# A change to a kernel

A Trainium2 kernel in Tile. Each change is traced through the code before it is run; then its result is given, and at the end why.

## The inputs

From the reference program:

~~~python
D_MODEL = 1024
BATCH = 1
SEQ = 512
DEPTH = 2
N_EVEN = (DEPTH + 1) // 2
N_ODD = DEPTH // 2
Q_BLOCK = 128
RMS_EPS = 1e-6
NEG_INF = -1e30
FOX_HEADS = 8
FOX_HEAD_DIM = 64
FOX_WIDTH = FOX_HEADS * FOX_HEAD_DIM
FORGET_BIAS_MEAN = 3.0
MLA_HEADS = 8
MLA_NOPE_DIM = 64
MLA_ROPE_DIM = 32
MLA_V_DIM = 64
MLA_Q_RANK = 384
MLA_KV_RANK = 256
ROPE_THETA = 10000.0
EVEN_IN_WIDTH = 3 * FOX_WIDTH + FOX_HEADS + MLA_Q_RANK + MLA_KV_RANK + MLA_ROPE_DIM
EVEN_MIX_WIDTH = FOX_WIDTH + MLA_HEADS * MLA_V_DIM
DIFF_HEADS = 8
DIFF_HEAD_DIM = 64
DIFF_V_DIM = 2 * DIFF_HEAD_DIM
ODD_IN_WIDTH = 4 * DIFF_HEADS * DIFF_HEAD_DIM + DIFF_HEADS * DIFF_V_DIM
ODD_MIX_WIDTH = DIFF_HEADS * DIFF_V_DIM
D_FF = 2816
CONV_WIDTH = 3
DEPTH_2 = 1
N_MIXERS = 2
DN_HEAD_DIM = 128
DN_HEADS = D_MODEL // DN_HEAD_DIM
DN_WIDTH = DN_HEADS * DN_HEAD_DIM
DN_CONV = 4
DN_CHUNK = 64
DN_IN = 4 * DN_WIDTH + 2 * DN_HEADS
SWA_HEAD_DIM = 64
SWA_HEADS = D_MODEL // SWA_HEAD_DIM
WINDOW = 128
def setup_inputs(seed=0):
    out = dict(first_inputs(seed))
    for name, value in second_inputs(seed + 1).items():
        if name != "x":
            out[name + "_2"] = value
    return out
def setup_inputs(seed=0):
    import zlib
    import numpy as np
    out = dict(_drawn_inputs(seed))
    spreads = {}
    factors = {'odd_lambda_k1': 2.72,
     'ffn_conv_b': 3.096,
     'norm_mix_2': 6.371,
     'norm_mlp_2': 18.443,
     'norm_final_2': 8.071,
     'dn_norm_w_2': 23.086}
    for name, (base, spread) in spreads.items():
        noise = np.random.default_rng([zlib.crc32(name.encode()), seed]).standard_normal(out[name].shape)
        drawn = base * np.exp(spread * noise) if base else spread * noise
        out[name] = jnp.asarray(drawn.astype(out[name].dtype))
    for name, factor in factors.items():
        out[name] = (out[name] * factor).astype(out[name].dtype)
    return out
~~~

## The kernel

This version passes the check below. Parts that the changes do not touch are left out, as marked.

~~~python
import math
from contextlib import ExitStack, contextmanager
from functools import partial
import numpy as np
import concourse.bass as bass
import concourse.tile as tile
from concourse import mybir
F32 = mybir.dt.float32
F32R = mybir.dt.float32r
BF16 = mybir.dt.bfloat16
U8 = mybir.dt.uint8
AF = mybir.ActivationFunctionType
ALU = mybir.AluOpType
AX = mybir.AxisListType
PSUM = bass.MemoryType.PSUM
S = 512
D = 1024
P = 128
NT = S // P
KC = D // P
EPS = 1e-6
NEG = -1e30
# ... lines 23 to 28 stand in the diff
EF = 2, 1, 2, 2, 1, 2, 2, 2, 2
EF0 = 3, 1, 1, 2, 1, 2, 2, 2, 2
LAMBDA_INIT = 0.8 - 0.6 * math.exp(-0.3 * 1)
class Out:
    def __init__(self, K, act, nk, wsrc):
        self.K, self.act, self.nk, self.wsrc = K, act, nk, wsrc
        self.banks, self.ws, self.done = {}, {}, set()
    def bank(self, h, t):
        pair = h, t // 2
        if pair not in self.banks:
            self.banks[pair] = [self.K.ps("abcd"[2 * h + t // 2], "o") for _ in range(2)]
        return self.banks[pair][t % 2]
    def weight(self, k, eng=None):
        if k not in self.ws:
            self.ws[k] = self.K.wtile(self.wsrc(k), eng=eng)
        return self.ws[k]
    def mm(self, k, t, h):
        if (k, t, h) in self.done:
            return
        self.done.add((k, t, h))
# ... lines 49 to 54 stand in the diff
    def __init__(self, nc, tc, a, ctx):
        self.nc, self.tc, self.a = nc, tc, a
        pool = lambda name, **kw: ctx.enter_context(tc.tile_pool(name=name, bufs=1, **kw))
        self.const = pool("const")
        self.hp = pool("hp")
        self.wp = pool("wp")
        self.small = pool("small")
        self.psum = pool("psum", space=PSUM)
        self.ident = self.const.tile([P, P], F32, name="ident")
        nc.gpsimd.dma_start(self.ident, a["cst_ident"])
        self.eps = self.const.tile([P, 1], F32, name="eps")
        nc.vector.memset(self.eps, EPS)
        self.one = self.const.tile([P, 1], F32, name="one")
        nc.vector.memset(self.one, 1.0)
        self.mhalf = self.const.tile([P, 1], F32, name="mhalf")
        nc.vector.memset(self.mhalf, -0.5)
        self.dram = pool("dram", space=bass.MemoryType.DRAM)
        self.open_x()
        ctx.callback(self.close_x)
        self.lnexp()
        self.hT = None
    def open_x(self):
        self.xp = self.tc.alloc_tile_pool(name="xp", bufs=1, side="right", reuse_waits="tile")
        self.sp = self.xp
        self.x = self.xp.tile([P, NT, D], F32, name="x")
    def close_x(self):
        self.xp.release()
    def spill_x(self):
        self.xd = self.dram.tile([P, NT * D], F32, name="xd")
        self.nc.sync.dma_start(self.xd, self.x.rearrange("p t d -> p (t d)"))
        self.close_x()
    def reload_x(self):
        self.open_x()
        for t in range(NT):
            self.nc.sync.dma_start(self.x[:, t, :], self.xd[:, t * D:(t + 1) * D])
    def pool(self, name, **kw):
        return self.tc.tile_pool(name=name, bufs=1, reuse_waits="tile", **kw)
    def pad(self, pool, nbytes):
        pool.tile([P, nbytes // 4], F32, name=f"pad{nbytes}")
    def ps(self, tag, name="ps"):
        return self.psum.tile([P, 512], F32, tag=tag, name=name, bufs=2)
    def scr(self, name="scr"):
        return self.sp.tile([P, D], F32, tag="scr", name=name, bufs=3)
    def halves(self, name):
        scr = self.scr(name)
        return scr[:, 0:512], scr[:, 512:]
    def junk(self):
        return self.sp.tile([P, D], BF16, tag="junk", name="junk")
# ... lines 103 to 107 left out
    def sm(self, shape, name, bufs=2):
        return self.small.tile(shape, F32, tag=name, name=name, bufs=bufs)
    def gain(self, row, n=D):
        g = self.sp.tile([P, D], F32, tag="gain", name="gain", bufs=2)
        self.nc.sync.dma_start(g[:, :n], row.partition_broadcast(P))
        return g
    def split(self, hi, lo, src, eng=None):
        i = self.nc.scalar.copy(hi, src)
        return i.ins, (eng or self.nc.vector).tensor_tensor(lo, src, hi.bitcast(F32), ALU.subtract).ins
    def wload(self, src, n=1024):
        raw = self.wp.tile([P, 1024], F32, tag="raw", name="raw", bufs=2)
        self.nc.sync.dma_start(raw[:, :n], src)
        return raw
    def wtile(self, src, n=1024, eng=None):
        return self.wsplit(self.wload(src, n), n, eng)
    def wsplit(self, raw, n=1024, eng=None):
        parts, lo = self.wsteps(raw, n, eng)
        lo()
        return parts
    def wsteps(self, raw, n=1024, eng=None):
        hi = self.wp.tile([P, 1024], F32R, tag="whi", name="whi", bufs=4)
        lo = self.wp.tile([P, 1024], F32R, tag="wlo", name="wlo", bufs=4)
        self.nc.scalar.copy(hi[:, :n], raw[:, :n])
        return (hi, lo), lambda: (eng or self.nc.vector).tensor_tensor(lo[:, :n], raw[:, :n], hi.bitcast(F32)[:, :n], ALU.subtract)
    def mm3(self, out, lhs, rhs, start, stop, **kw):
        mm = self.nc.tensor.matmul
        mm(out, lhs[0], rhs[0], start=start, stop=False, **kw)
        mm(out, lhs[0], rhs[1], start=False, stop=False, **kw)
        return mm(out, lhs[1], rhs[0], start=False, stop=stop, **kw)
    def lnexp(self):
        self.tc.keep_in_program_order(self.nc.scalar.preload_act_table_set("natural_log_exp_and_others"))
    def rstd(self, ss, n, name="rstd"):
        nc = self.nc
        w = int(ss.shape[1])
        u = self.sm([P, w], name + "u")
        r = self.sm([P, w], name + "r")
        nc.vector.tensor_scalar(u, ss, 1.0 / n, EPS, ALU.mult, ALU.add)
        nc.gpsimd.tensor_tensor(r, u, self.mhalf.to_broadcast([P, w]), ALU.pow)
        return r
    def new_hT(self):
        hi = self.hp.tile([P, KC, S], F32R, tag="hhi", name="hhi")
        lo = self.hp.tile([P, KC, S], F32R, tag="hlo", name="hlo")
        self.hT = (hi, lo)
    def scale(self, t):
# ... lines 152 to 158 stand in the diff
        gain = self.gain(self.a["g_pre"][i])
        st = {}
        def scale(t):
            st[t] = self.scale(t)
        def mul(t):
            scr = self.scr("nrm")
            nc.vector.scalar_tensor_tensor(scr, self.x[:, t, :], st[t], gain, ALU.mult, ALU.mult)
# ... lines 166 to 172 stand in the diff
        def parts(t):
            for half in range(2):
                view = st[t][half].rearrange("p (j q) -> p j q", j=4)
                sl = (slice(None), slice(half * 4, half * 4 + 4), slice(t * P, (t + 1) * P))
                self.split(hi[sl], lo[sl], view)
        return scale, mul, turn, parts
    def postnorm_add(self, gain_row):
        nc = self.nc
        gain = self.gain(gain_row)
        st = {}
        def scale(t, ps):
            sq = self.junk()
            ss = self.sm([P, 2], "po_ss")
            for h in range(2):
                nc.scalar.activation(sq[:, h * 512:(h + 1) * 512], ps[h], AF.Square, accum_out=ss[:, h:h + 1])
            sum_ = self.sm([P, 1], "po_st")
            nc.vector.tensor_tensor(sum_, ss[:, 0:1], ss[:, 1:2], ALU.add)
            st[t] = self.rstd(sum_, D, "po_r"), self.scr("post")
        def mul(t, ps):
            scr = st[t][1]
            for h in range(2):
                c = slice(h * 512, (h + 1) * 512)
                nc.vector.tensor_tensor(scr[:, c], ps[h], gain[:, c], ALU.mult)
        def add(t, ps):
            r, scr = st[t]
            nc.vector.scalar_tensor_tensor(self.x[:, t, :], scr, r, self.x[:, t, :], ALU.mult, ALU.add)
        return scale, mul, add
    def plain_add(self):
        def nothing(t, ps):
            pass
        def add(t, ps):
            for h in range(2):
                c = slice(h * 512, (h + 1) * 512)
                self.nc.vector.tensor_tensor(self.x[:, t, c], ps[h], self.x[:, t, c], ALU.add)
        return nothing, nothing, add
    def proj_A(self, ps, w, M, nk, rhs, cols=slice(0, S), woff=0):
        for k in range(nk):
            self.step_A(ps, w, M, nk, rhs, k, cols, woff)
    def step_A(self, ps, w, M, nk, rhs, k, cols, woff=0):
        sl = slice(woff + k * M, woff + (k + 1) * M)
        self.mm3(ps[:M, cols], (w[0][:, sl], w[1][:, sl]), (rhs[0][:, k, cols], rhs[1][:, k, cols]),
                 k == 0, k == nk - 1)
    def proj_B(self, ps, t, ws, kper, N, lhs, ks=None, nk=KC):
# ... lines 216 to 221 left out
    def proj_out(self, out, finish, nxt=None, tail=4):
# ... lines 223 to 236 left out
        order = [(k, h) for k in range(body, nk) for h in range(2)]
        def block(t, i0=0, i1=2 * tail):
            for k, h in order[i0:i1]:
                out.mm(k, t, h)
        banks = lambda t: (out.bank(0, t), out.bank(1, t))
# ... lines 242 to 252 left out
        i, (srcs, run) = nxt
        f_scale, f_mul, f_add = (lambda t, f=f: f(t, banks(t)) for f in finish)
        E = mybir.EngineType
        scale, mul, turn, parts = self.prenorm(i)
        ws2 = []
        def weight(eng=None):
            if len(ws2) < len(srcs):
                ws2.append(self.wtile(*srcs[len(ws2)], eng=eng))
        with self.tc.manual_schedule(engines={E.PE, E.Activation, E.DVE}):
# ... lines 262 to 295 left out
            steps = run(ws2)
# ... lines 297 to 305 left out
    def transpose_P(self, PT, Pt, qb, name, copy=None):
# ... lines 307 to 312 left out
        src = pt[:, :n * P].rearrange("p (k q) -> p k q", k=n)
        copy = copy or (nc.vector.tensor_copy if qb % 2 else nc.scalar.copy)
        copy(dst, src)
    def head_pair(self, pp, score, v, vcol):
        nc = self.nc
        mm = nc.tensor.matmul
        PTs = [pp.tile([P, NT, S], F32, tag="PT", name="PT", bufs=2) for _ in range(2)]
        st = {}
# ... lines 321 to 339 left out
        def turn(qb, j):
            self.transpose_P(PTs[j], st[qb, j][0], qb, "ptr", nc.scalar.copy)
        po = []
        def pv():
# ... lines 344 to 360 left out
                mla = wo.tile([P, 4, S], F32R, name="mhi"), wo.tile([P, 4, S], F32R, name="mlo")
# ... lines 362 to 365 left out
    def _even_attention(self, pp, fox, oT, out):
        nc, a = self.nc, self.a
        hT = self.hT
        mm = nc.tensor.matmul
# ... lines 370 to 398 left out
        ps = self.ps("c", "kr")
# ... lines 400 to 405 left out
        nc.scalar.activation(e, e, AF.Exp, scale=-1.0)
        nc.scalar.activation(e, e, AF.Ln, bias=self.one[G, :])
# ... lines 408 to 427 left out
        E = mybir.EngineType
        rr = [(slice(64 * j, 64 * j + 64), slice(64 - 64 * j, 128 - 64 * j)) for j in range(2)]
        ws, w_lo = {}, {}
        def w_hi(name, src, n=1024, eng=None):
            ws[name], w_lo[name] = self.wsteps(self.wload(src, n), n, eng)
        def weight(name, src, n=1024, eng=None):
            w_hi(name, src, n, eng)
            w_lo[name]()
        def fox_project(i):
# ... lines 437 to 439 left out
            steps = [(1, lambda n=n, k=k, ps=ps: self.step_A(ps, ws[n, i], P, KC, hT, k, slice(0, S)))
# ... lines 441 to 461 left out
        def compress(c0, n, name, nw, cost):
            W = n * P
            kper = KC // nw
            steps = []
            turns = []
            def block(t):
                st = {}
                def step(k):
                    if k == 0:
                        st["ps"] = self.ps("c", "c")
                    self.proj_B(st["ps"], t, [ws[name, i] for i in range(nw)], kper, W, hT, [k])
                def stat():
                    ss = self.sm([P, 1], "c_ss")
                    nc.scalar.activation(self.junk()[:, 0:W], st["ps"][:, 0:W], AF.Square, accum_out=ss)
                    st["r"] = self.rstd(ss, W, "c_r")
                def norm():
                    st["c"] = self.scr("c")
                    nc.vector.scalar_tensor_tensor(st["c"][:, 0:W], st["ps"][:, 0:W], st["r"], gq[:, c0 * P:c0 * P + W], ALU.mult, ALU.mult)
                def turn():
                    st["pt"] = pt = self.ps("b", "ct")
                    for j in range(n):
                        nc.tensor.transpose(pt[:, j * P:(j + 1) * P], st["c"][:, j * P:(j + 1) * P], self.ident)
                def put():
                    sl = (slice(None), slice(c0, c0 + n), slice(t * P, (t + 1) * P))
                    self.split(cT[0][sl], cT[1][sl], st["pt"][:, :W].rearrange("p (j q) -> p j q", j=n))
                return [(cost, partial(step, k)) for k in range(KC)], stat, norm, turn, put
            return [block(t) for t in range(NT)]
        def flat(blocks, late=None):
            steps, rest = [], list(late or [])
# ... lines 491 to 509 left out
        class Head2:
            def __init__(h, i):
                h.i = i
                h.q, h.k = queries[i % 2], keys[i % 2]
                h.pq = {}
# ... lines 515 to 541 left out
        for c, step in steps:
# ... lines 543 to 545 left out
        for step in splits[1:]:
            step()
        pv_ = out_ = nothing
        with self.tc.manual_schedule(engines={E.PE, E.Activation, E.DVE}):
            for i in range(4):
                scores, divide, turn, pv, po = self.head_pair(pp, score, fv, 128 * i)
# ... lines 552 to 633 left out
        steps, late = flat(compress(0, 3, "cq", 4, 0.75), late[3:])
        for c, step in steps:
# ... lines 636 to 653 left out
        nxt = Head2(1)
# ... lines 655 to 657 left out
        with self.tc.manual_schedule(engines={E.PE, E.Activation, E.DVE}):
            for i in range(4):
                scores, divide, turn, pv, po = self.head_pair(pp, h.score, mv, 128 * i)
# ... lines 661 to 715 left out
                h, nxt = nxt, then
# ... lines 717 to 735 left out
    def _odd_attention(self, pp, ohi, olo, out):
        nc, a = self.nc, self.a
        hT = self.hT
        mm = nc.tensor.matmul
# ... lines 740 to 768 left out
        ws, w_lo = {}, [nothing] * 20
# ... lines 770 to 774 left out
        def project(h):
# ... lines 776 to 779 left out
            steps = [lambda i=i, k=k, ps=ps: self.step_A(ps, ws[2 * h + i], P, KC, hT, k, slice(0, S))
# ... lines 781 to 794 left out
        def attend(h):
            qs, ks = heads[h]
            bias = biases[h % 2]
# ... lines 798 to 829 left out
            def pv(qb):
# ... lines 831 to 846 left out
            def scale():
                r = st["r"]
                st["o"] = o = pp.tile([P, NT, P], F32, tag="o", name="o", bufs=1)
                nc.vector.tensor_tensor(o, po3, r.unsqueeze(2).to_broadcast([P, NT, P]), ALU.mult)
# ... lines 851 to 859 left out
        E = mybir.EngineType
# ... lines 861 to 865 left out
        for step in fills + splits:
# ... lines 867 to 871 left out
        with self.tc.manual_schedule(engines={E.PE, E.Activation, E.DVE}):
            pv_, norm_, scale_, turn_, lo_ = [nothing] * 5
            for h in range(8):
                scores, combine, turn_P, pv, norm, scale, turn_o, o_lo = attend(h)
# ... lines 876 to 945 left out
    def head_A(self, srcs):
        def run(ws):
            pss = [self.ps("ac"[i % 2], "head") for i in range(len(ws))]
            self.head = ws, pss
            return [partial(self.step_A, ps, w, P, KC, self.hT, k, slice(0, 256)) for w, ps in zip(ws, pss) for k in range(KC)]
        return [(src, 1024) for src in srcs], run
    def head_rest(self):
        ws, pss = self.head
        for w, ps in zip(ws, pss):
            self.proj_A(ps, w, P, KC, self.hT, slice(256, 512))
        return pss
    def head_B(self, srcs):
        def run(ws):
            pss = [self.ps("c", "headb") for t in range(2)]
            self.head = ws, pss
            return [partial(self.proj_B, pss[t], t, ws, 2, 512, self.hT, (k,)) for k in range(KC) for t in range(2)]
        return [(src, 1024) for src in srcs], run
    def head_block(self, t, ws=None):
        if ws is None and t < 2:
            return self.head[1][t]
        ps = self.ps("c", "tok")
        self.proj_B(ps, t, ws or self.head[0], 2, 512, self.hT)
        return ps
    def dn_head(self):
        w = self.a["dn_wqkv"]
        def run(ws):
            pss = [self.ps("acac"[i], "head") for i in range(4)]
            self.head = ws, pss
            return [partial(self.step_A, pss[i], ws[i], P if i else 40, KC, self.hT, k, slice(0, 256))
                    for i in range(4) for k in range(KC)]
        return [(self.a["dn_wba"], 8 * 40)] + [(w[i], 1024) for i in (1, 0, 4)], run
    def dn_head_rest(self, i):
        ws, pss = self.head
        self.proj_A(pss[i], ws[i], P if i else 40, KC, self.hT, slice(256, 512))
        return pss[i]
    def ffn_head(self, l):
        return self.head_A([self.a["ff_wup"][l, i] for i in range(4)])
    def mlp_head(self):
# ... lines 984 to 1013 stand in the diff
        with self.pool("dn_o") as op_:
            self.pad(op_, 384)
            wq = [op_.tile([P, 8, 4, 64], F32, tag=f"wq{t}", name=f"wq{t}") for t in range(NT)]
            new_parts = lambda t: op_.tile([P, 2, 8, P], F32R, tag=f"wq{t}", name=f"gp{t}")
            nw = op_.tile([P, 1], F32, name="dnw")
            nc.sync.dma_start(nw, a["dn_nw"])
            with self.pool("dn") as pp, self.smalls(pp):
                hd = [dict(h=h, wq=[w[:, h] for w in wq]) for h in range(8)]
                with self.pool("dn_t") as tp:
                    st = {}
# ... lines 1024 to 1031 left out
                    for _ in gates:
# ... lines 1033 to 1039 left out
                    for d in hd:
                        self._dn_v(tp, pp, st, d)
                        for _ in range(4):
                            next(solve, None)
                    for _ in solve:
# ... lines 1045 to 1048 left out
            self.proj_out(out, self.plain_add(), nxt)
    def _dn_tail(self, sp, pp, st, hd, new_parts, nw):
        nc, a = self.nc, self.a
        wz = lambda half: [self.wtile(a["dn_wz"][4 * half + i]) for i in range(4)]
# ... lines 1053 to 1062 left out
        for half in range(2):
# ... lines 1064 to 1076 left out
        with self.tc.manual_schedule(engines={mybir.EngineType.PE}):
# ... lines 1078 to 1114 left out
    def _dn_gates(self, tp, pp, st):
        nc, a = self.nc, self.a
        mm = nc.tensor.matmul
# ... lines 1118 to 1120 left out
        raw = tp.tile([P, 2, S], F32, tag="qk", name="dcst", bufs=2)
# ... lines 1122 to 1126 left out
        st["Z"] = [pp.tile([P, NT, 64], F32, name=f"Z{i}") for i in range(4)]
# ... lines 1128 to 1131 left out
        st["half"] = pp.tile([P, 2], F32, name="half")
        nc.vector.tensor_copy(st["half"], raw[:, 0, 322:324])
# ... lines 1134 to 1141 left out
        st["cw"] = pp.tile([P, 24, 4], F32, name="dcw")
# ... lines 1143 to 1145 left out
        ps = self.dn_head_rest(0)
# ... lines 1147 to 1153 left out
        def sm(name):
            return pp.tile([P, NT, 8], F32, name=name)
# ... lines 1156 to 1179 left out
        pg = self.ps("a", "gc")
# ... lines 1181 to 1190 left out
            nc.gpsimd.tensor_scalar(egm[:, :, c, :], eg, st["half"][:, c:c + 1], None, ALU.mult)
# ... lines 1192 to 1209 left out
        st.update(nlb=nlb, gc=gc, kd=kd, gl=gl, egm=egm, rows=rows, erows=erows)
    def _dn_conv(self, st, h, i, c):
        nc, cw = self.nc, st["cw"]
# ... lines 1213 to 1227 left out
        mm = nc.tensor.matmul
# ... lines 1229 to 1278 left out
    def _dn_v(self, tp, pp, st, d):
# ... lines 1280 to 1283 left out
        pv = self.ps("a", "vt")
# ... lines 1285 to 1288 left out
    def _dn_solve(self, tp, st):
# ... lines 1290 to 1295 left out
        A = tp.tile([n, 32, 32], F32, tag="A", name="A")
        V = tp.tile([n, 32, 32], F32, tag="V", name="V")
        nd = st["nd"]
        for b in range(4):
            src = bass.AP(tensor=nd.tensor, offset=nd.offset + 32 * b * 2048 + 32 * (b % 2), ap=[[64, 32], [2048, 32], [1, 32]])
# ... lines 1301 to 1316 left out
    def _dn_post(self, tp, pp, st, d):
        nc = self.nc
        mm = nc.tensor.matmul
        h, N = d["h"], d["N"]
        v3 = lambda ap: ap.rearrange("p (t d) -> p t d", t=NT)
        Z = st["Z"][h % 4]
# ... lines 1323 to 1335 left out
        py = self.ps("b", "Y")
# ... lines 1337 to 1354 left out
    def _dn_scan(self, pp, st, heads, grp):
        nc = self.nc
        mm = nc.tensor.matmul
# ... lines 1358 to 1361 left out
        for c in range(8):
# ... lines 1363 to 1365 left out
            p1 = self.ps(tag, "ws")
# ... lines 1367 to 1379 left out
            for i in range(4):
                mm(p1[ro, i * P:(i + 1) * P], heads[i]["attn"][r, t, :], dv(i), start=state is None and i == 0, stop=i == 3,
                   skip_group_check=True)
# ... lines 1383 to 1395 left out
        for step in self._dn_z_steps(sp, t, ws, z, 0):
            step()
        return z[0]
    def _dn_z_steps(self, sp, t, ws, z, key):
        got = []
        def step(k):
            if k == 0:
                got.append(self.ps("c", "z"))
            self.proj_B(got[0], t, ws, 2, 512, self.hT, (k,))
            if k == KC - 1:
                z[key] = sp.tile([P, 4, P], F32, tag="z", name="z", bufs=6)
                self.nc.scalar.activation(z[key], got[0].rearrange("p (h d) -> p h d", h=4), AF.Silu)
        return [partial(step, k) for k in range(KC)]
    def _dn_norm(self, sp, st, t, half):
        nc = self.nc
        hs = slice(4 * half, 4 * half + 4)
        junk = sp.tile([P, 4, P], F32, tag="junk", name="zj", bufs=2)
        nc.scalar.activation(junk, st["u"][:, t, hs, :], AF.Square)
        ss = self.sm([P, 4], "dz_ss", 2)
        nc.vector.tensor_reduce(ss, junk, axis=AX.X, op=ALU.add)
        nc.gpsimd.tensor_tensor(ss, ss, st["rq2"][:, t, hs], ALU.mult)
        nc.gpsimd.tensor_scalar(ss, ss, 1.0 / P, EPS, ALU.mult, ALU.add)
        r = self.sm([P, 4], "dz_r", 2)
# ... lines 1419 to 1421 left out
    def _dn_parts(self, st, t, half, z, r, gp, nw):
        nc = self.nc
        hs = slice(4 * half, 4 * half + 4)
        uv = st["u"][:, t, hs, :]
        nc.vector.tensor_tensor(z, z, r.unsqueeze(2).to_broadcast([P, 4, P]), ALU.mult)
        (nc.gpsimd if t < NT - 1 else nc.vector).tensor_tensor(uv, uv, z, ALU.mult)
        pt = self.ps("b", "ozt")
        for j in range(4):
            nc.tensor.transpose(pt[:, j * P:(j + 1) * P], uv[:, j, :], self.ident)
        pv = pt.rearrange("p (j s) -> p j s", j=4)
        hi, lo = gp[:, 0, hs, :], gp[:, 1, hs, :]
        nc.scalar.mul(hi, pv, nw)
        nc.vector.scalar_tensor_tensor(lo, pv, nw, hi.bitcast(F32), ALU.mult, ALU.subtract)
    def seven(self, q):
        nc = self.nc
        nc.vector.tensor_tensor(q[:, 2], q[:, 1], q[:, 7], ALU.subtract)
# ... lines 1438 to 1480 stand in the diff
            self.pad(pp, 384)
            def put(ps, t, h, sign):
                c = self.x[:, t, h * 512:h * 512 + 512]
                nc.vector.tensor_tensor(c, c, ps, ALU.add if sign > 0 else ALU.subtract)
            def up(part, j):
                if part == 0 and j < 2:
                    pss = first[2 * j:2 * j + 2]
                else:
                    pss = [self.ps("ab"[i], "up") for i in range(2)]
                    for i, ps in enumerate(pss):
                        self.proj_A(ps, self.wtile(a["ml_wup"][part * 8 + 2 * j + i]), P, KC, self.hT)
                q = pp.tile([P, 8, 256], F32, tag="q", name="q", bufs=1)
                for i, ps in enumerate(pss):
                    r = q[:, 0:2] if i else q[:, 6:8]
                    nc.scalar.activation(r, ps.rearrange("p (h s) -> p h s", h=2), AF.Relu)
                    nc.vector.tensor_tensor(r, r, r, ALU.mult)
                self.seven(q)
                return q
# ... lines 1499 to 1515 stand in the diff
        load = lambda t: nc.sync.dma_start(K.x[:, t, :], a["x"][t * P:(t + 1) * P, :])
        load(0)
        scale, mul, turn, parts = K.prenorm(0)
        E = mybir.EngineType
        with tc.manual_schedule(engines={E.PE, E.DVE, E.Activation}):
            scale(0)
            mul(0)
            ws = [K.wtile(a["ev_wv"][0])]
            load(1)
            turn(0)
            parts(0)
            scale(1)
            mul(1)
            ps = K.ps("c", "headb")
            K.proj_B(ps, 0, ws, 2, 512, K.hT, range(0, 2))
            ws.append(K.wtile(a["ev_wv"][1]))
            turn(1)
            parts(1)
            K.proj_B(ps, 0, ws, 2, 512, K.hT, range(2, 4))
            for i in range(2, 4):
                ws.append(K.wtile(a["ev_wv"][i]))
                K.proj_B(ps, 0, ws, 2, 512, K.hT, range(2 * i, 2 * i + 2))
        for t in range(2, NT):
            load(t)
            scale(t)
            mul(t)
        K.head = ws, [ps, K.ps("c", "headb")]
        K.proj_B(K.head[1][1], 1, ws, 2, 512, K.hT)
        for t in range(2, NT):
            turn(t)
            parts(t)
        K.even_mixer(a["g_post"][0], (1, K.ffn_head(0)))
        K.conv_ffn(0, a["g_post"][1], (2, K.head_B([a["od_wv"][i] for i in range(4)])))
        K.odd_mixer(a["g_post"][2], (3, K.ffn_head(1)))
        K.conv_ffn(1, a["g_post"][3], (4, K.dn_head()))
        K.deltanet((5, K.mlp_head()))
        gf = K.gain(a["g_pre"][6])
        def final(ps, t, last, sign):
            y, sq = K.scr("y"), K.junk()
            ss = K.sm([P, 2], "fin_ss")
# ... lines 1556 to 1578 left out
def pack_quarters(w):
    g = w.shape[0] // (4 * P)
    return w.reshape(g, 2, 2, P, 2, 512).transpose(0, 2, 4, 3, 1, 5).reshape(g, 4, P, 1024)
def consts():
# ... lines 1583 to 1600 left out
    same = blk[:, None] == blk[None, :]
    half = lambda b: np.repeat((blk == b).astype(np.float32)[:, None], P, 1)
# ... lines 1603 to 1620 left out
def pack(inp):
# ... lines 1622 to 1625 left out
    a["g_pre"] = np.stack([mp[0], fp[0], mp[1], fp[1], g["norm_mix_2"][0], g["norm_mlp_2"][0], g["norm_final_2"]])
    a["g_post"] = np.stack([mo[0], fo[0], mo[1], fo[1]])
    w = g["even_w_in"][0]
    r = np.arange
    sw = lambda base: np.concatenate([base + r(16, 32), base + r(16)])
    kr = 1544 + 640
    a["ev_wv"] = pack_B(w[:, 1024:1536], 2)
    a["ev_wkr"] = pack_A(w, np.concatenate([kr + r(32), sw(kr), 1536 + r(8)]))
    a["ev_wqk"] = np.stack([pack_A(w, (512 * (j % 2) + 128 * (j // 2)) + r(128)) for j in range(8)])
    a["ev_wcq"] = pack_B(w[:, 1544:1544 + 384], 2)
    a["ev_wckv"] = pack_B(w[:, 1928:1928 + 256], 4)
    a["ev_cnorm"] = np.concatenate([g["even_q_norm"][0], g["even_kv_norm"][0]])
    a["ev_bf"] = g["even_b_forget"][0].reshape(8, 1)
    uq, ukv = g["even_w_uq"][0], g["even_w_ukv"][0]
    a["ev_wuv"] = pack_B(ukv.reshape(256, 8, 128)[:, :, 64:].reshape(256, 512), 2)[0]
    t = []
    for i in range(4):
        parts = [pack_A(uq, np.concatenate([96 * h + r(96), sw(96 * h + 64)])) for h in (2 * i, 2 * i + 1)]
        kn = ukv.reshape(256, 8, 128)[:, 2 * i:2 * i + 2, :64].reshape(256, 128)
        t.append(np.concatenate(parts + [pack_A(kn, r(128))], 1))
    a["ev_wuqk"] = np.stack(t)
    a["ev_wout"] = g["even_w_out"][0].reshape(8, P, D)
    w = g["odd_w_in"][0]
    a["od_wqk"] = np.stack([pack_A(w, 1024 * (j % 2) + 128 * (j // 2) + r(128)) for j in range(16)])
    a["od_wv"] = np.concatenate([pack_B(w[:, 2048:2560], 2), pack_B(w[:, 2560:3072], 2)])
    a["od_lam"] = np.stack([g["odd_lambda_q1"][0], g["odd_lambda_k1"][0], g["odd_lambda_q2"][0], g["odd_lambda_k2"][0]])
    a["od_subln"] = g["odd_subln"][0].reshape(P, 1)
    a["od_wout"] = g["odd_w_out"][0].reshape(8, P, D)
    up = g["ffn_w_up"]
    a["ff_wup"] = np.stack([np.stack([pack_A(up[l], (DFF * (j % 2) + 128 * (j // 2)) + r(128)) for j in range(2 * NFF)])
# ... lines 1656 to 1662 stand in the diff
    ba[:, 0:8], ba[:, 32:40] = w[:, 4096:4104], w[:, 4104:4112]
    a["dn_wba"] = pack_A(ba, r(40))
    a["dn_wz"] = np.concatenate([pack_B(w[:, 3072:3584], 2), pack_B(w[:, 3584:4096], 2)])
    a["dn_conv"] = g["dn_conv_w_2"][0].reshape(4, 24, P).transpose(2, 1, 0)
    a["dn_gv"] = np.stack([g["dn_a_log_2"][0], g["dn_dt_bias_2"][0]])
    a["dn_nw"] = g["dn_norm_w_2"][0].reshape(P, 1)
    a["dn_wout"] = g["dn_w_out_2"][0].reshape(8, P, D)
    up = g["mlp_w_up_2"][0]
    a["ml_wup"] = np.stack([pack_A(up, 128 * j + r(128)) for j in range(32)])
    a["ml_wdown"] = pack_quarters(g["mlp_w_down_2"][0]).reshape(4, 2, 4, P, 1024)
    return {k: np.ascontiguousarray(v) for k, v in a.items()}
def kernel(**inputs):
# ... lines 1675 to 1678 left out
    a = {k: nc.dram_tensor("in_" + k, v.shape, mybir.dt.from_np(v.dtype), kind="ExternalInput").ap() for k, v in arrays.items()}
    a["out"] = nc.dram_tensor("out_0", (S, D), F32, kind="ExternalOutput").ap()
# ... lines 1681 to 1683 left out
    return r.results[0]["out_0"].reshape(1, S, D)
~~~

## The check

Each version is built for the chip and then run in the instruction-level simulator with its race detector on. The run must end, and the outputs must be finite and agree with the reference within bounds. A version can fail by a data race, a semaphore race, a deadlock, NaN or inf, wrong values, a read of memory that it has not written, or a refusal by the build. The simulator fills memory that was never written with NaN and refuses most reads of bytes that still belong to an earlier tile. Tile gives a tile its slot at its first write; tiles of one tag take their slots in the order in which the code first writes them, while other ready work may be reordered; a deadlock over slots is found when the kernel is built. The race detector takes semaphore waits and drains, with what follows from them, as order. Queue order serves between TensorE's matmuls and transposes, except in the row-tile case below; on another engine it does not order a compute instruction's write after an earlier compute instruction's read, whatever the distance. It also counts as data races, when nothing orders them, two engines on one PSUM bank and 32-partition quadrant, reads included; two matmuls from different row tiles of one tiling mode into one bank and quadrant; and two Pool instructions in which different Q7 cores both read or both write the same 16 partitions, the cores being counted from each operand's start partition. A wait on an engine's compute instruction covers its earlier compute instructions. Most reads of SBUF or PSUM bytes last written under another tensor's name are refused, padding included.

## Change 1, to the kernel above

~~~diff
--- before.py
+++ after.py
@@ -23,6 +23,7 @@
 DFF = 2816
 NFF = DFF // P
 DFF2 = 4096
+FPARTS = 3, 4, 4
 SPLIT = 8
 KA = 2
 FA, FB, FC, FD, FE = 6, 1, 1, 2, 1
@@ -49,6 +50,51 @@
         whi, wlo = self.weight(k)
         c = slice(h * 512, (h + 1) * 512)
         self.K.mm3(self.bank(h, t), self.act(k, t), (whi[:, c], wlo[:, c]), k == 0, k == self.nk - 1)
+class Seven:
+    PLAN = [(6, (0,), "X", 0, 0, 1), (2, (0, 1), "Z", 1, 1, -1), (0, (2,), "Y", 0, 0, 1), (3, (0, 3), "X", 0, 1, -1),
+            (5, (3,), "Z", 0, 1, -1), (4, (1, 3), "X", 1, 1, -1), (1, (0, 2), "X", 1, 0, 1)]
+    TAGS = {"X": "c", "Y": "a", "Z": "d"}
+    def __init__(self, K, pool, srcs):
+        self.K, self.srcs, self.A = K, srcs, []
+        self.banks, self.ws = {}, {}
+        self.raws = [[pool.tile([P, 1024], F32, tag="quarter", name="quarter", bufs=8) for _ in range(4)] for _ in srcs]
+    def load(self, g):
+        for raw, src in zip(self.raws[g], self.srcs[g]):
+            self.K.nc.sync.dma_start(raw[:, :src.shape[-1]], src)
+    def weights(self, i, eng=None):
+        if i > 6 or i in self.ws:
+            return
+        quarter, *others = self.PLAN[i][1]
+        for other in others:
+            for r, src in zip(self.raws, self.srcs):
+                self.K.nc.gpsimd.dma_start(r[quarter][:, :src[other].shape[-1]], src[other], accum_op=ALU.add)
+        self.ws[i] = [self.K.wsplit(r[quarter], src[quarter].shape[-1], eng) for r, src in zip(self.raws, self.srcs)]
+    def mm(self, i, j, b):
+        slot, _, bank = self.PLAN[i][:3]
+        if bank not in self.banks:
+            self.banks[bank] = [i] + [self.K.ps(self.TAGS[bank], bank) for _ in range(2)]
+        first = self.banks[bank][0] == i and j == 0
+        k, c = slice(b * P, b * P + P), slice(j % 2 * 512, j % 2 * 512 + 512)
+        w, (hi, lo) = self.ws[i][j // 2], self.A[j]
+        self.K.mm3(self.banks[bank][1 + b], (hi[:, slot, k], lo[:, slot, k]), (w[0][:, c], w[1][:, c]),
+                   first, j == len(self.A) - 1, skip_group_check=True)
+    def block(self, i, b):
+        for j in range(len(self.A)):
+            self.mm(i, j, b)
+    def sums(self, i, b):
+        _, _, bank, half, h, sign = self.PLAN[i]
+        return self.banks[bank][1 + b], 2 * half + b, h, sign
+    def run(self, i0, i1, put, done=None):
+        self.weights(i0)
+        for i in range(i0, i1):
+            self.weights(i + 1)
+            order = [(j, b) for j in range(len(self.A)) for b in range(2)]
+            if i > 3:
+                order.sort(key=lambda jb: jb[1])
+            for j, b in order:
+                self.mm(i, j, b)
+            for b in range(2):
+                (done if done and i in (4, 6) else put)(*self.sums(i, b))
 def parts(hi, lo):
     return lambda k, t: (hi[:, k, t * P:(t + 1) * P], lo[:, k, t * P:(t + 1) * P])
 class Kern:
@@ -152,7 +198,7 @@
         ss = self.sm([P, 1], "pn_ss")
         self.nc.scalar.activation(self.junk(), self.x[:, t, :], AF.Square, accum_out=ss)
         return self.rstd(ss, D, "pn_r")
-    def prenorm(self, i):
+    def prenorm(self, i, first="ac"):
         nc = self.nc
         self.new_hT()
         hi, lo = self.hT
@@ -166,7 +212,7 @@
             st[t] = scr
         def turn(t):
             scr = st[t]
-            st[t] = [self.ps(("ac" if t < 2 else "bd")[half], "pn_t") for half in range(2)]
+            st[t] = [self.ps((first if t < 2 else "bd")[half], "pn_t") for half in range(2)]
             for c in range(KC):
                 j = c % 4
                 nc.tensor.transpose(st[t][c // 4][:, j * P:(j + 1) * P], scr[:, c * P:(c + 1) * P], self.ident)
@@ -984,30 +1030,151 @@
         return self.head_A([self.a["ml_wup"][i] for i in range(4)])
     def conv_ffn(self, l, gain_post, nxt):
         nc, a = self.nc, self.a
+        xd = self.dram.tile([P, NT, D], F32, name=f"xf{l}")
+        for t in range(NT):
+            nc.sync.dma_start(xd[:, t, :], self.x[:, t, :])
         with self.pool(f"ff{l}") as pp:
             cw = pp.tile([P, NFF, 4], F32, name="cw")
             nc.sync.dma_start(cw, a["ff_conv"][l])
-            self.pad(pp, 32 + 256 * l)
-            ahi = pp.tile([P, NFF, S], F32R, name="ahi")
-            alo = pp.tile([P, NFF, S], F32R, name="alo")
-            for j in range(NFF):
-                if j == 0:
-                    first = self.head_rest()
-                if j < 2:
-                    pg, pv = first[2 * j:2 * j + 2]
+            self.pad(pp, 32)
+            def up(pair):
+                q = pp.tile([P, 8, 256], F32, tag="q", name="q", bufs=1)
+                for i in range(2):
+                    j = 2 * pair + i
+                    if j < 2:
+                        pg, pv = first[2 * j:2 * j + 2]
+                    else:
+                        pg, pv = self.ps("a", "gate"), self.ps("b", "val")
+                        for m, ps in enumerate((pg, pv)):
+                            self.proj_A(ps, self.wtile(a["ff_wup"][l, 2 * j + m]), P, KC, self.hT)
+                    c = (q[:, 0:2] if i else q[:, 6:8]).rearrange("p h s -> p (h s)")
+                    nc.scalar.activation(c, pg, AF.Identity, bias=cw[:, j, 3:4], scale=cw[:, j, 2:3])
+                    for sft in (1, 2):
+                        nc.vector.scalar_tensor_tensor(c[:, sft:], pg[:, :S - sft], cw[:, j, 2 - sft:3 - sft], c[:, sft:],
+                                                       ALU.mult, ALU.add)
+                    nc.scalar.activation(c, c, AF.Gelu_apprx_tanh)
+                    nc.vector.tensor_tensor(c, c, pv, ALU.mult)
+                self.seven(q)
+                return q
+            touched = set()
+            def put(ps, t, h, sign):
+                c = self.x[:, t, h * 512:h * 512 + 512]
+                if (t, h) in touched:
+                    nc.vector.tensor_tensor(c, c, ps, ALU.add if sign > 0 else ALU.subtract)
                 else:
-                    pg, pv = self.ps("a", "gate"), self.ps("b", "val")
-                    for i, ps in enumerate((pg, pv)):
-                        self.proj_A(ps, self.wtile(a["ff_wup"][l, 2 * j + i]), P, KC, self.hT)
-                c = pp.tile([P, S], F32, tag="cv", name="cv", bufs=2)
-                nc.scalar.activation(c, pg, AF.Identity, bias=cw[:, j, 3:4], scale=cw[:, j, 2:3])
-                for sft in (1, 2):
-                    nc.vector.scalar_tensor_tensor(c[:, sft:], pg[:, :S - sft], cw[:, j, 2 - sft:3 - sft], c[:, sft:],
-                                                   ALU.mult, ALU.add)
-                nc.scalar.activation(c, c, AF.Gelu_apprx_tanh)
-                nc.vector.tensor_tensor(c, c, pv, ALU.mult)
-                self.split(ahi[:, j, :], alo[:, j, :], c)
-            self.proj_out(Out(self, parts(ahi, alo), NFF, lambda k: a["ff_wdown"][l, k]), self.postnorm_add(gain_post), nxt)
+                    nc.scalar.mul(c, ps, float(sign))
+                    touched.add((t, h))
+            first = self.head_rest()
+            q = up(0)
+            pair = 0
+            for part, n in enumerate(FPARTS):
+                srcs = [[a["ff_wq2"][l, pair // 2 + g, i] for i in range(4)] for g in range(n // 2)]
+                if n % 2:
+                    srcs.append([a["ff_wq1"][l, i] for i in range(4)])
+                down = Seven(self, pp, srcs)
+                for j in range(n):
+                    if j:
+                        q = up(pair + j)
+                    self.seven_parts(pp, down, q)
+                    if j % 2 == 0:
+                        down.load(j // 2)
+                pair += n
+                if pair < NFF // 2:
+                    q = up(pair)
+                    down.run(0, 7, put)
+                else:
+                    down.run(0, 4, put)
+                    self.ffn_tail(down, put, xd, gain_post, nxt)
+    def ffn_tail(self, down, put, xd, gain_row, nxt):
+        nc = self.nc
+        i, (srcs, run) = nxt
+        gain = self.gain(gain_row)
+        E = mybir.EngineType
+        scale, mul, turn, parts = self.prenorm(i, "bd")
+        col = lambda h: slice(h * 512, h * 512 + 512)
+        ws2, xr, st = [], {}, {}
+        def weight(eng=None):
+            if len(ws2) < len(srcs):
+                ws2.append(self.wtile(*srcs[len(ws2)], eng=eng))
+        def reload(t):
+            xr[t] = self.scr("xr")
+            nc.sync.dma_start(xr[t], xd[:, t, :])
+        def square(t, h):
+            if t not in st:
+                st[t] = self.sm([P, 2], "po_ss")
+            nc.scalar.activation(self.junk()[:, col(h)], self.x[:, t, col(h)], AF.Square, accum_out=st[t][:, h:h + 1])
+        def gained(t, h):
+            nc.vector.tensor_tensor(self.x[:, t, col(h)], self.x[:, t, col(h)], gain[:, col(h)], ALU.mult)
+        def half(t, h):
+            square(t, h)
+            gained(t, h)
+        def root(t):
+            sum_ = self.sm([P, 1], "po_st")
+            nc.vector.tensor_tensor(sum_, st[t][:, 0:1], st[t][:, 1:2], ALU.add)
+            st[t] = self.rstd(sum_, D, "po_r")
+        def add(t):
+            nc.vector.scalar_tensor_tensor(self.x[:, t, :], self.x[:, t, :], st[t], xr[t], ALU.mult, ALU.add)
+        with self.tc.manual_schedule(engines={E.PE, E.Activation, E.DVE}):
+            reload(0)
+            reload(1)
+            down.weights(5)
+            half(0, 0)
+            half(1, 0)
+            down.block(4, 0)
+            put(*down.sums(4, 0))
+            down.weights(6)
+            half(0, 1)
+            root(0)
+            down.block(4, 1)
+            put(*down.sums(4, 1))
+            add(0)
+            half(1, 1)
+            root(1)
+            scale(0)
+            down.block(5, 0)
+            put(*down.sums(5, 0))
+            mul(0)
+            add(1)
+            scale(1)
+            down.block(5, 1)
+            put(*down.sums(5, 1))
+            reload(2)
+            half(2, 1)
+            down.block(6, 0)
+            turn(0)
+            mul(1)
+            parts(0)
+            put(*down.sums(6, 0))
+            down.block(6, 1)
+            weight(nc.gpsimd)
+            turn(1)
+            weight()
+            parts(1)
+            reload(3)
+            half(2, 0)
+            root(2)
+            put(*down.sums(6, 1))
+            half(3, 1)
+            half(3, 0)
+            add(2)
+            root(3)
+            weight()
+            scale(2)
+            add(3)
+            weight(nc.gpsimd)
+            mul(2)
+            scale(3)
+            mul(3)
+            steps = run(ws2)
+            n = len(steps)
+            for j, step in enumerate(steps):
+                step()
+                if j == n * 3 // 4:
+                    turn(2)
+                    parts(2)
+                if j == n * 29 // 32:
+                    turn(3)
+                    parts(3)
     def deltanet(self, nxt):
         nc, a = self.nc, self.a
         self.spill_x()
@@ -1438,43 +1605,10 @@
         nc.vector.scalar_tensor_tensor(q[:, 3], q[:, 2], -1.0, q[:, 6], ALU.mult, ALU.subtract)
         nc.vector.tensor_tensor(q[:, 4], q[:, 6], q[:, 7], ALU.subtract)
         nc.vector.scalar_tensor_tensor(q[:, 5], q[:, 3], -1.0, q[:, 0], ALU.mult, ALU.subtract)
-    def quarters(self, pool, srcs):
-        got = []
-        for src in srcs:
-            got.append(pool.tile([P, 1024], F32, tag="quarter", name="quarter", bufs=8))
-            self.nc.sync.dma_start(got[-1], src)
-        return got
-    def seven_out(self, A, raws, put, done):
-        nc = self.nc
-        n = len(A)
-        tags = {"X": "c", "Y": "a", "Z": "d"}
-        held = {}
-        def ready(quarter, *others):
-            for other in others:
-                for r in raws:
-                    nc.vector.tensor_tensor(r[quarter], r[quarter], r[other], ALU.add)
-            return [self.wsplit(r[quarter]) for r in raws]
-        plan = [(6, (0,), "X", (put, 0, 0, 1)), (2, (0, 1), "Z", (put, 1, 1, -1)), (0, (2,), "Y", (put, 0, 0, 1)),
-                (3, (0, 3), "X", (put, 0, 1, -1)), (5, (3,), "Z", (done, 0, 1, -1)),
-                (4, (1, 3), "X", (put, 1, 1, -1)), (1, (0, 2), "X", (done, 1, 0, 1))]
-        ws = ready(*plan[0][1])
-        for i, (slot, _, bank, (take, half, h, sign)) in enumerate(plan):
-            nxt = ready(*plan[i + 1][1]) if i < 6 else None
-            start = bank not in held
-            if start:
-                held[bank] = [self.ps(tags[bank], bank) for _ in range(2)]
-            ps = held[bank]
-            order = [(j, b) for j in range(n) for b in range(2)]
-            if i > 3:
-                order.sort(key=lambda jb: jb[1])
-            for j, b in order:
-                k, c = slice(b * P, b * P + P), slice(j % 2 * 512, j % 2 * 512 + 512)
-                w, (hi, lo) = ws[j // 2], A[j]
-                self.mm3(ps[b], (hi[:, slot, k], lo[:, slot, k]), (w[0][:, c], w[1][:, c]),
-                         start and j == 0, j == n - 1, skip_group_check=True)
-            for b in range(2):
-                take(ps[b], 2 * half + b, h, sign)
-            ws = nxt
+    def seven_parts(self, pool, down, q):
+        j = len(down.A)
+        down.A.append([pool.tile([P, 7, 256], F32R, tag=f"{n}{j}", name=n, bufs=1) for n in ("mhi", "mlo")])
+        self.split(*down.A[j], q[:, 0:7])
     def mlp(self, final):
         nc, a = self.nc, self.a
         with self.pool("mlp") as pp:
@@ -1499,17 +1633,16 @@
             first = self.head_rest()
             q = up(0, 0)
             for part in range(4):
-                A, raws = [], []
+                down = Seven(self, pp, [[a["ml_wdown"][part, g, i] for i in range(4)] for g in range(2)])
                 for j in range(4):
                     if j:
                         q = up(part, j)
-                    A.append([pp.tile([P, 7, 256], F32R, tag=f"{n}{j}", name=n, bufs=1) for n in ("mhi", "mlo")])
-                    self.split(*A[j], q[:, 0:7])
+                    self.seven_parts(pp, down, q)
                     if j % 2 == 0:
-                        raws.append(self.quarters(pp, [a["ml_wdown"][part, j // 2, i] for i in range(4)]))
+                        down.load(j // 2)
                 if part < 3:
                     q = up(part + 1, 0)
-                self.seven_out(A, raws, put, put if part < 3 else final)
+                down.run(0, 7, put, final if part == 3 else None)
 def build(nc, tc, a):
     with ExitStack() as ctx:
         K = Kern(nc, tc, a, ctx)
@@ -1656,7 +1789,10 @@
                             for l in range(2)])
     cw = np.concatenate([g["ffn_conv_w"], g["ffn_conv_b"][:, None, :]], 1)
     a["ff_conv"] = np.ascontiguousarray(cw.reshape(2, 4, NFF, P).transpose(0, 3, 2, 1))
-    a["ff_wdown"] = g["ffn_w_down"].reshape(2, NFF, P, D)
+    wd = g["ffn_w_down"]
+    cut = 4 * P, 6 * P
+    a["ff_wq2"] = np.stack([pack_quarters(np.concatenate([wd[l, :cut[0]], wd[l, cut[1]:]])) for l in range(2)])
+    a["ff_wq1"] = wd[:, cut[0]:cut[1]].reshape(2, 2, P, 2, 512).transpose(0, 1, 3, 2, 4).reshape(2, 4, P, 512)
     w = g["dn_w_in_2"][0]
     a["dn_wqkv"] = np.stack([pack_A(w, 1024 * (j % 3) + 128 * (j // 3) + r(128)) for j in range(24)])
     ba = np.zeros((D, 40), np.float32)
~~~

### Trace

1. Hunks in order.
- `FPARTS = 3, 4, 4` is added.
- Class `Seven` holds the seven-product plan, PSUM tags c/a/d, tiles of tag "quarter" (bufs 8), and accumulating DMAs from DRAM.
- `prenorm` takes `first`, the PSUM tags of turns 0 and 1.
- `conv_ffn` spills x to DRAM tile `xf{l}`, builds q, runs three parts and overwrites x. New `ffn_tail` does the norm, residual and next head.
- `quarters` and `seven_out` go; `seven_parts` comes; `mlp` uses `Seven`.
- `pack` replaces `ff_wdown` by `ff_wq2` and `ff_wq1`.

2. Packing: do rows meet the right activations? Pairs 0,1 are rows 0 to 4P; pair 2 is rows 4P to 6P; pairs 3 to 10 are the rest. `ff_wq2` keeps 20P rows, so `pack_quarters` gives 5 groups. Part 0: pair=0, n=3, group index 0 plus `ff_wq1`. Part 1: pair=3, 3//2=1, groups 1,2. Part 2: pair=7, groups 3,4. `pack_quarters` orders a quarter as (k-block, column half), with the pair in the group at columns 0 or 512. `ff_wq1` after `transpose(0, 1, 3, 2, 4)` has the same (k-block, column half) index at width 512. For j=2, `j // 2` is 1 and `j % 2` is 0, so columns 0:512 of the narrow group are read, all written. The packing agrees.

3. Quarter sums: the old code added `r[other]` on VectorE; the new one adds `src[other]` by `gpsimd.dma_start(..., accum_op=ALU.add)`. In plan order r0 is split, r0+=1, r2, r0+=3, r3, r1+=3, r0+=2. Each old `r[other]` was still unmodified when added: r1 changes only at i=5, and r2 and r3 never change. So the original DRAM quarter is the same value. The Trainium skill ties accumulation during DMA to the GpSimd queue, which is used, and warns that nothing holds the bytes between its read and write. The bytes are a tile: the first load, the split's reads and the next accumulate all touch that tile, so Tile places completion waits between them. No two accumulates onto one quarter fall within one `weights` call, because every entry has at most one other. This closes.

4. PSUM accumulation. `first` is true only when the bank's recorded i matches and j==0: X at i=0, Z at 1, Y at 2. At i=3 X continues without start, and likewise Z at 4 and X at 5 and 6. Each b has its own bank, so no other group's clear falls inside one. The readout at i=0 precedes the writes of i=3 through tile dependencies. The old `start and j == 0` gave the same flags, and `done` at i in (4, 6) matches the old plan.

5. x overwrite: is every half first written rather than added? (0/1,h0) comes at i=0, (2/3,h1) at i=1, (0/1,h1) at i=3 with sign -1, (2/3,h0) at i=6; each enters `touched` through `scalar.mul(c, ps, float(sign))`. The old x went to `xd` by four DMAs earlier in the code, so the overwrite waits for those reads. The norm that read x ran in the previous mixer. The spill covers all four t before any `put`.

6. conv loop. `up(0)` takes first[0:2] and first[2:4], the four head tiles; pairs 1 to 10 use tags a and b. Inside `up`, i=0 fills q[:,6:8] and i=1 q[:,0:2], as in `mlp`. q has one slot: `seven_parts` reads q before the next `up` writes it. A tiles with bufs=1 are rewritten only after the previous `run`. The next part's `up(pair)` precedes `run`, so Y's two a banks are asked for after it.

7. Space. The new pool is cw 352 + pad 32 + q 8192 + quarters 32768 + A 8×7168=57344, which is 98688 bytes. The mlp pool is pad 384 + 8192 + 32768 + 57344 = 98688, and mlp opens beside the reopened x pool. The old conv pool, 94592, was smaller, but the passing mlp size shows the fit with the same outer pools.

8. Tail weights against four whi/wlo slots. `run(0,4)` ends having prepared ws4. `weights(5)` takes ws3's slots after product 3. `weights(6)` is traced between block(4,0) and block(4,1), and needs ws4's slots, still to be read by block(4,1). Could this lock? ScalarE and VectorE stop at the copies until PE issues block(4,1). That block needs only ws4, A and the Z bank b=1, nothing later on ScalarE or VectorE: put(4,0) stands ahead of the lo step on VectorE and reads block(4,0), which is done. PE proceeds and frees the slots. ws2[0] and ws2[1] then take ws5's slots after block(5,1), ws2[2] and ws2[3] ws6's after block(6,1); both blocks precede in PE order. Four `weight` calls match four srcs of each head.

9. scr slots (3): xr0, xr1, nrm0; reload(2) wants xr0, freed by add(0); mul(1) wants xr1, freed by add(1), earlier on VectorE; reload(3) wants nrm0, freed by turn(0). add(2) and turn(1) precede mul(2), and add(3) precedes it too. No circle. po_ss (2 slots): half(2,1) follows root(0), half(3,1) follows root(1). pn_r: scale(2) follows mul(0), scale(3) follows mul(1).

10. PSUM in the tail. turn(0) and turn(1) use b and d; d belonged to Z until put(4,0) and put(4,1), both earlier on VectorE. The head's c tiles wait for put(6,0) and put(6,1), traced before `run(ws2)`. turn(2) and turn(3) reuse b,d after parts(0) and parts(1). Had "ac" been kept, turn(0) would have wanted c under X; "bd" avoids that.

11. Cross-engine order. PE: block(6,0) needs put(5,0); turn(0) needs mul(0), which follows put(5,0); block(6,1) needs put(5,1). VectorE: put(5,1), mul(1), parts(0) lo, put(6,0). parts(0) needs turn(0), which stands before block(6,1) on PE. ScalarE: square(2,1), then the parts(0) copy, which needs turn(0). No arrow returns.

12. Values in the tail. half(0,0) and half(1,0) follow i=2, complete for h0. half(0,1) follows put(4,0), half(1,1) put(4,1), half(2,1) put(5,0), half(2,0) put(6,0), half(3,*) put(5,1) and put(6,1). Square precedes the in-place gain, and add gives x*r + xr, with xr the spilled x. hT is renewed after the last `up`, so no `up` projection reads the new tile.

13. Operands: GpSimd touches only SBUF; puts read one PSUM operand. The builder's handling of `accum_op` is not in the printed lines, and neither is the inside of `manual_schedule`.

14. No fault survives. The riskiest new access is the accumulating DMA into a quarter already split, closed by its tile dependencies; next is `weights(6)` before block(4,1), closed by PE needing nothing behind it. The forecast is a pass.

Verdict before the run: it passes the check (chance of passing: 82 in 100).

### Result

The version passed the check. It also gave the right result on a Trainium2 chip.

## Why change 1 passed

A near version deadlocked:

~~~text
DeadlockException: Deadlock detected!
Tile gain_7407 (needed by I-7408, InstDMACopy from kernel.py::158) is waiting for a slot of tag 'gain' (without tag= or offset=, a tile's tag is its name) of pool 'xp' (bufs=2); all of that tag's slots are held by gain_5166, gain_5170.
Tile raw_5393 (needed by I-5394, InstDMACopy from kernel.py::165) is waiting for a slot of tag 'raw' (without tag= or offset=, a tile's tag is its name) of pool 'wp' (bufs=2); all of that tag's slots are held by raw_5341, raw_5357.
Tile pn_t_5313 (needed by I-5318, InstMatmult from kernel.py::218) is waiting for a slot of tag 'c' of pool 'psum' (bufs=2); all of that tag's slots are held by X_5030, X_5031.
[cut]
~~~

From that version to this one:

~~~diff
--- before.py
+++ after.py
@@ -199,5 +199,5 @@
         self.nc.scalar.activation(self.junk(), self.x[:, t, :], AF.Square, accum_out=ss)
         return self.rstd(ss, D, "pn_r")
-    def prenorm(self, i):
+    def prenorm(self, i, first="ac"):
         nc = self.nc
         self.new_hT()
@@ -213,5 +213,5 @@
         def turn(t):
             scr = st[t]
-            st[t] = [self.ps(("ac" if t < 2 else "bd")[half], "pn_t") for half in range(2)]
+            st[t] = [self.ps((first if t < 2 else "bd")[half], "pn_t") for half in range(2)]
             for c in range(KC):
                 j = c % 4
@@ -1091,5 +1091,5 @@
         gain = self.gain(gain_row)
         E = mybir.EngineType
-        scale, mul, turn, parts = self.prenorm(i)
+        scale, mul, turn, parts = self.prenorm(i, "bd")
         col = lambda h: slice(h * 512, h * 512 + 512)
         ws2, xr, st = [], {}, {}
~~~

It could most easily have broken in `ffn_tail`. `turn(0)` and `turn(1)` need PSUM slots before the last readouts of bank X, which holds both slots of tag "c" until `put(*down.sums(6, 0))` and `put(*down.sums(6, 1))`. What keeps it right is `self.prenorm(i, "bd")`: tag "b" was last used by `up`, and Z's "d" slots are freed by `put(*down.sums(4, 0))` and `put(*down.sums(4, 1))`, both earlier on VectorE.

The near version called `self.prenorm(i)`, so `turn(0)` asked for "a" and "c". The message shows it: `pn_t_5313`, needed by an InstMatmult, waits for tag 'c', held by X_5030 and X_5031. The first X slot is freed only by `put(*down.sums(6, 0))`. On VectorE that stands behind `parts(0)`, which needs `turn(0)`. `block(6, 1)` also stands behind `turn(0)` on TensorE, so the circle closes. The waits on gain and raw are likely downstream.

The rule is that a tile needs a free slot of its tag at its first write, here inside fixed engine orders. It comes from the code and the message.

Order in the tail is kept by tile dependencies. The Trainium skill's warning about an accumulating DMA beside other accesses is met the same way: each quarter is one tile.

The trace in hindsight. Step 10 decided it: "Had "ac" been kept, turn(0) would have wanted c under X", exactly the near version's deadlock; step 11 walks the order around it. Recounted: 98688 bytes in both pools, 94592 in the old conv pool at l=0, five groups in `ff_wq2`, four `weight` calls for four srcs. Step 13 left `accum_op` and `manual_schedule` to unprinted code; the pass and the chip run settle both for this kernel. Step 7 leaned on the passing mlp pool's fit beside the same outer pools; the build settles that too.

To carry over. When transposes for the next stage are moved ahead of the last readouts inside a manual schedule, check for each PSUM tag they request that the instruction freeing its slot stands earlier on its engine than anything that waits for those transposes.
